# SSD chunk scan: causal masking of the decay matrix moved from the score matmul to the C·B product

A Trainium2 kernel in Tile, reviewed for correctness before it was run.

## The reference

~~~python
import math
import jax, jax.numpy as jnp
from jax import lax
import numpy as np
D_MODEL = 1024
BATCH = 1
SEQ = 1024
DEPTH = 1
MEM_LEN = 256
RMS_EPS = 1e-6
SB_HEADS = 16
SB_HEAD_DIM = 64
SB_WIDTH = SB_HEADS * SB_HEAD_DIM
SB_BLOCK = 128
SSM_EXPAND = 2
SSM_INNER = SSM_EXPAND * D_MODEL
SSM_HEAD_DIM = 64
SSM_HEADS = SSM_INNER // SSM_HEAD_DIM
SSM_GROUPS = 4
SSM_STATE = 128
SSM_CONV = 4
SSM_CHUNK = 128
SSM_CONV_DIM = SSM_INNER + 2 * SSM_GROUPS * SSM_STATE
XA_HEADS = 4
XA_HEAD_DIM = D_MODEL // XA_HEADS
FFN_HIDDEN = ((8 * D_MODEL + 767) // 768) * 256
IN_SIZES = (SB_WIDTH, SB_WIDTH, SB_WIDTH, SSM_INNER, SSM_CONV_DIM, SSM_HEADS, D_MODEL, D_MODEL)
IN_WIDTH = 3 * SB_WIDTH + SSM_INNER + SSM_CONV_DIM + SSM_HEADS + 2 * D_MODEL
kernel_name = "hybrid_stickbreak_ssd_gated_block"
def _split(a, sizes):
    idx = tuple(int(i) for i in np.cumsum(sizes)[:-1])
    return jnp.split(a, idx, axis=-1)
def rms_norm(x, g):
    xf = x.astype(jnp.float32)
    y = xf * lax.rsqrt(jnp.mean(xf * xf, axis=-1, keepdims=True) + RMS_EPS)
    return (y * g.astype(jnp.float32)).astype(x.dtype)
def stick_breaking_attention(q, k, v):
    bsz, seq = q.shape[0], q.shape[1]
    qf = jnp.swapaxes(q.astype(jnp.float32), 1, 2) * (SB_HEAD_DIM ** -0.5)
    kf = jnp.swapaxes(k.astype(jnp.float32), 1, 2)
    vf = jnp.swapaxes(v.astype(jnp.float32), 1, 2)
    outs = []
    for blk in range(seq // SB_BLOCK):
        t0 = blk * SB_BLOCK
        t1 = t0 + SB_BLOCK
        z = jnp.einsum('bhtd,bhsd->bhts', qf[:, :, t0:t1], kf[:, :, :t1])
        causal = jnp.arange(t1)[None, :] < (t0 + jnp.arange(SB_BLOCK))[:, None]
        log_1mb = jnp.where(causal, jax.nn.log_sigmoid(-z), 0.0)
        tail = lax.cumsum(log_1mb, axis=3, reverse=True)
        w = jnp.where(causal, jnp.exp(z + tail), 0.0)
        outs.append(jnp.einsum('bhts,bhsd->bhtd', w, vf[:, :, :t1]))
    o = jnp.concatenate(outs, axis=2)
    return jnp.swapaxes(o, 1, 2).reshape(bsz, seq, SB_WIDTH)
def ssd_chunked(x, dt, a, bm, cm):
    b, l, h, p = x.shape
    g, n = bm.shape[2], bm.shape[3]
    e = h // g
    c = l // SSM_CHUNK
    xc = (x * dt[..., None]).reshape(b, c, SSM_CHUNK, g, e, p)
    a_dt = (dt * a).reshape(b, c, SSM_CHUNK, g, e).transpose(0, 1, 3, 4, 2)
    a_cs = jnp.cumsum(a_dt, axis=-1)
    bc = bm.reshape(b, c, SSM_CHUNK, g, n)
    cc = cm.reshape(b, c, SSM_CHUNK, g, n)
    tril = jnp.tril(jnp.ones((SSM_CHUNK, SSM_CHUNK), dtype=bool))
    decay = jnp.exp(jnp.where(tril, a_cs[..., :, None] - a_cs[..., None, :], -jnp.inf))
    cb = jnp.einsum('bclgn,bcsgn->bcgls', cc, bc)
    y_diag = jnp.einsum('bcgls,bcgels,bcsgep->bclgep', cb, decay, xc)
    decay_to_end = jnp.exp(a_cs[..., -1:] - a_cs)
    states = jnp.einsum('bclgn,bcgel,bclgep->bcgepn', bc, decay_to_end, xc)
    chunk_decay = jnp.exp(a_cs[..., -1])
    def step(prev, inp):
        st, dec = inp
        return prev * dec[..., None, None] + st, prev
    init = jnp.zeros((b, g, e, p, n), dtype=states.dtype)
    _, prev_states = lax.scan(step, init, (jnp.moveaxis(states, 1, 0), jnp.moveaxis(chunk_decay, 1, 0)))
    prev_states = jnp.moveaxis(prev_states, 0, 1)
    y_off = jnp.einsum('bclgn,bcgepn,bcgel->bclgep', cc, prev_states, jnp.exp(a_cs))
    return (y_diag + y_off).reshape(b, l, h, p)
def ssd_branch(z, xbc, dt_raw, conv_w, conv_b, dt_bias, a_log, d_skip, g_norm):
    bsz, seq = xbc.shape[0], xbc.shape[1]
    xbc = lax.conv_general_dilated(
        xbc, conv_w[:, None, :].astype(xbc.dtype), window_strides=(1,),
        padding=[(SSM_CONV - 1, 0)], dimension_numbers=('NWC', 'WIO', 'NWC'),
        feature_group_count=SSM_CONV_DIM)
    xbc = jax.nn.silu(xbc.astype(jnp.float32) + conv_b.astype(jnp.float32))
    xs, bm, cm = _split(xbc, (SSM_INNER, SSM_GROUPS * SSM_STATE, SSM_GROUPS * SSM_STATE))
    dt = jax.nn.softplus(dt_raw.astype(jnp.float32) + dt_bias.astype(jnp.float32))
    a = -jnp.exp(a_log.astype(jnp.float32))
    xh = xs.reshape(bsz, seq, SSM_HEADS, SSM_HEAD_DIM)
    y = ssd_chunked(xh, dt, a,
                    bm.reshape(bsz, seq, SSM_GROUPS, SSM_STATE),
                    cm.reshape(bsz, seq, SSM_GROUPS, SSM_STATE))
    y = y + d_skip.astype(jnp.float32)[:, None] * xh
    y = y.reshape(bsz, seq, SSM_INNER) * jax.nn.silu(z.astype(jnp.float32))
    yg = y.reshape(bsz, seq, SSM_GROUPS, SSM_INNER // SSM_GROUPS)
    yg = yg * lax.rsqrt(jnp.mean(yg * yg, axis=-1, keepdims=True) + RMS_EPS)
    return yg.reshape(bsz, seq, SSM_INNER) * g_norm.astype(jnp.float32)
def memory_cross_attention(h, mem_n, w_xq, w_xkv, w_xo):
    bsz, seq = h.shape[0], h.shape[1]
    q = (h @ w_xq).reshape(bsz, seq, XA_HEADS, XA_HEAD_DIM)
    k, v = _split(mem_n @ w_xkv, (D_MODEL, D_MODEL))
    k = k.reshape(bsz, MEM_LEN, XA_HEADS, XA_HEAD_DIM)
    v = v.reshape(bsz, MEM_LEN, XA_HEADS, XA_HEAD_DIM)
    s = jnp.einsum('bshd,bmhd->bhsm', q.astype(jnp.float32), k.astype(jnp.float32)) * (XA_HEAD_DIM ** -0.5)
    p = jax.nn.softmax(s, axis=-1)
    o = jnp.einsum('bhsm,bmhd->bshd', p, v.astype(jnp.float32)).reshape(bsz, seq, D_MODEL)
    return o.astype(h.dtype) @ w_xo
def swiglu(h, w_gu, w_down):
    gate, up = _split(h @ w_gu, (FFN_HIDDEN, FFN_HIDDEN))
    return (jax.nn.silu(gate) * up) @ w_down
def setup_inputs(seed: int = 0) -> dict:
    key = jax.random.key(seed)
    ks = jax.random.split(key, 32)
    f32 = jnp.float32
    def dense(k, shape, fan_in):
        return jax.random.normal(k, shape, f32) * (fan_in ** -0.5)
    def gain(k, shape):
        return 1.0 + 0.02 * jax.random.normal(k, shape, f32)
    dt0 = jnp.exp(jax.random.uniform(ks[5], (DEPTH, SSM_HEADS), f32,
                                     minval=math.log(1e-3), maxval=math.log(1e-1)))
    dt_bias = dt0 + jnp.log(-jnp.expm1(-dt0))
    a_log = jnp.log(jax.random.uniform(ks[6], (DEPTH, SSM_HEADS), f32, minval=1.0, maxval=16.0))
    return {
        "x": jax.random.normal(ks[0], (BATCH, SEQ, D_MODEL), f32),
        "mem": jax.random.normal(ks[1], (BATCH, MEM_LEN, D_MODEL), f32),
        "g_pre_mix": gain(ks[2], (DEPTH, D_MODEL)),
        "w_in": dense(ks[3], (DEPTH, D_MODEL, IN_WIDTH), D_MODEL),
        "conv_w": dense(ks[4], (DEPTH, SSM_CONV, SSM_CONV_DIM), SSM_CONV),
        "conv_b": 0.01 * jax.random.normal(ks[7], (DEPTH, SSM_CONV_DIM), f32),
        "dt_bias": dt_bias,
        "a_log": a_log,
        "d_skip": 1.0 + 0.1 * jax.random.normal(ks[8], (DEPTH, SSM_HEADS), f32),
        "g_ssm_norm": gain(ks[9], (DEPTH, SSM_INNER)),
        "w_br_att": dense(ks[10], (DEPTH, SB_WIDTH, D_MODEL), SB_WIDTH),
        "w_br_ssm": dense(ks[11], (DEPTH, SSM_INNER, D_MODEL), SSM_INNER),
        "w_mix_out": dense(ks[12], (DEPTH, D_MODEL, D_MODEL), D_MODEL),
        "g_post_mix": gain(ks[13], (DEPTH, D_MODEL)),
        "g_pre_xa": gain(ks[14], (DEPTH, D_MODEL)),
        "g_mem": gain(ks[15], (DEPTH, D_MODEL)),
        "w_xq": dense(ks[16], (DEPTH, D_MODEL, D_MODEL), D_MODEL),
        "w_xkv": dense(ks[17], (DEPTH, D_MODEL, 2 * D_MODEL), D_MODEL),
        "w_xo": dense(ks[18], (DEPTH, D_MODEL, D_MODEL), D_MODEL),
        "g_post_xa": gain(ks[19], (DEPTH, D_MODEL)),
        "g_pre_ffn": gain(ks[20], (DEPTH, D_MODEL)),
        "w_gu": dense(ks[21], (DEPTH, D_MODEL, 2 * FFN_HIDDEN), D_MODEL),
        "w_down": dense(ks[22], (DEPTH, FFN_HIDDEN, D_MODEL), FFN_HIDDEN),
        "g_post_ffn": gain(ks[23], (DEPTH, D_MODEL)),
    }
def reference(x, mem, g_pre_mix, w_in, conv_w, conv_b, dt_bias, a_log, d_skip, g_ssm_norm,
              w_br_att, w_br_ssm, w_mix_out, g_post_mix, g_pre_xa, g_mem, w_xq, w_xkv, w_xo,
              g_post_xa, g_pre_ffn, w_gu, w_down, g_post_ffn):
    bsz, seq = x.shape[0], x.shape[1]
    for l in range(DEPTH):
        h = rms_norm(x, g_pre_mix[l])
        q, k, v, z, xbc, dt_raw, ga, gs = _split(h @ w_in[l], IN_SIZES)
        o_att = stick_breaking_attention(
            q.reshape(bsz, seq, SB_HEADS, SB_HEAD_DIM),
            k.reshape(bsz, seq, SB_HEADS, SB_HEAD_DIM),
            v.reshape(bsz, seq, SB_HEADS, SB_HEAD_DIM)).astype(x.dtype)
        o_ssm = ssd_branch(z, xbc, dt_raw, conv_w[l], conv_b[l], dt_bias[l], a_log[l],
                           d_skip[l], g_ssm_norm[l]).astype(x.dtype)
        merged = jax.nn.sigmoid(ga) * (o_att @ w_br_att[l]) + jax.nn.sigmoid(gs) * (o_ssm @ w_br_ssm[l])
        x = x + rms_norm(merged @ w_mix_out[l], g_post_mix[l])
        h = rms_norm(x, g_pre_xa[l])
        mem_n = rms_norm(mem, g_mem[l])
        x = x + rms_norm(memory_cross_attention(h, mem_n, w_xq[l], w_xkv[l], w_xo[l]), g_post_xa[l])
        h = rms_norm(x, g_pre_ffn[l])
        x = x + rms_norm(swiglu(h, w_gu[l], w_down[l]), g_post_ffn[l])
    return x
_drawn_inputs = setup_inputs
def setup_inputs(seed=0):
    import zlib
    import numpy as np
    out = dict(_drawn_inputs(seed))
    spreads = {}
    factors = {'conv_b': 6.044,
     'g_ssm_norm': 4.316,
     'g_post_mix': 3.446,
     'g_pre_xa': 4.465,
     'g_mem': 3.002,
     'g_post_xa': 12.957,
     'g_pre_ffn': 11.753,
     'g_post_ffn': 23.603}
    for name, (base, spread) in spreads.items():
        noise = np.random.default_rng([zlib.crc32(name.encode()), seed]).standard_normal(out[name].shape)
        drawn = base * np.exp(spread * noise) if base else spread * noise
        out[name] = __import__('jax').numpy.asarray(drawn.astype(out[name].dtype))
    for name, factor in factors.items():
        out[name] = (out[name] * factor).astype(out[name].dtype)
    return out
~~~

## The kernel before

This version passed the check below.

Parts that the change does not touch are left out, as marked.

~~~python
from contextlib import ExitStack
import concourse.bass as bass
import concourse.tile as tile
from concourse import mybir
from concourse.masks import make_identity
from concourse._compat import with_exitstack
F32 = mybir.dt.float32
F32R = mybir.dt.float32r
BF16 = mybir.dt.bfloat16
AF = mybir.ActivationFunctionType
ALU = mybir.AluOpType
PSUM = bass.MemoryType.PSUM
DRAM = bass.MemoryType.DRAM
P = 128
S = 1024
D = 1024
KT = D // P
NCH = S // P
HALF = 512
EPS = 1e-6
C_Q, C_K, C_V, C_Z = 0, 1024, 2048, 3072
C_X, C_DT, C_GA = 5120, 8192, 8224
NH, HD = 16, 64
NG, GH = 4, 8
FFN = 2816
NF = FFN // P
ML = 256
FILL_LEFT, FILL_RIGHT = 96, 224
@with_exitstack
def hybrid_block(ctx, tc, a, out, dbg=None):
    nc = tc.nc
    V, A, G, T = nc.vector, nc.scalar, nc.gpsimd, nc.tensor
    def pool(stack, name, bufs=1, space=None, side=None):
        kw = {} if space is None else {"space": space}
        if side is not None:
            kw["side"] = side
        if space is not DRAM:
            kw["reuse_waits"] = "tile"
        return stack.enter_context(tc.tile_pool(name=name, bufs=bufs, **kw))
    uid = [0]
    def mk(pl, shape, dt, tag, bufs=None):
        uid[0] += 1
        kw = {} if bufs is None else {"bufs": bufs}
        return pl.tile(shape, dt, tag=tag, name=f"{tag}_{uid[0]}", **kw)
    dram = pool(ctx, "scratch", 1, DRAM)
    def scr(name, shape, dt=F32):
        return dram.tile(shape, dt, tag=name, name=name)
    x_in, w_in = a["x"][0], a["w_in"][0]
    xs_d = [scr(f"xs_d{g}", [S, HALF]) for g in range(NG)]
    zs_d = scr("zs_d", [S, 2048])
    bf_d = scr("bf_d", [NG, P, S])
    cf_d = scr("cf_d", [NG, P, S])
    bt_d = [scr(f"bt_d{g}", [S, P]) for g in range(NG)]
    v_d = scr("v_d", [S + 1, D])
    g_d = scr("g_d", [2 * D, S])
    o_d = scr("o_d", [D, S])
    sum_d = scr("sum_d", [2, 32, S])
    key_d = scr("key_d", [2, 32, S])
    end_d = scr("end_d", [1, NCH, 32])
    dt_d = scr("dt_d", [32, S])
    hb_d = [scr(f"hb_d{i}", [P, 4, HALF]) for i in range(2)]
    kT_d = scr("kT_d", [P, KT, ML])
    vx_d = scr("vx_d", [ML, D])
    gu_d = scr("gu_d", [FFN, S])
    x2_d = scr("x2_d", [S, D])
    x3_d = scr("x3_d", [S, D])
    u_d = scr("u_d", [4, P, HALF])
    turn = [0]
    def hi_sb(o, i, eng=None):
        if eng is None:
            turn[0] += 1
            eng = "pa"[turn[0] % 2]
        if eng == "p":
            G.tensor_scalar(o, i, 1.0, 0.0, ALU.mult, ALU.add)
        elif eng == "v":
            V.tensor_copy(o, i)
        else:
            A.activation(o, i, AF.Copy)
    def lo_of(o, i, hi, eng=V):
        eng.tensor_tensor(o, i, hi.bitcast(F32), ALU.subtract)
    def mm3(ps, sh, sl, mh, ml, start, stop):
        first = T.matmul(ps, sh, mh, start=start, stop=False)
        T.matmul(ps, sh, ml, start=False, stop=False)
        T.matmul(ps, sl, mh, start=False, stop=stop)
        return first
    def load_split(wp, src, shape, rb=3, eng=None):
        raw = mk(wp, shape, F32, "wraw", bufs=rb)
        nc.sync.dma_start(raw, src)
        hi = mk(wp, shape, F32R, "whi")
        lo = mk(wp, shape, F32R, "wlo")
        hi_sb(hi, raw, eng)
        lo_of(lo, raw, hi)
        return hi, lo
    def colblock(w, c0, n=P):
        return w[:, c0:c0 + n].rearrange("(k p) f -> p k f", p=P)
    cp = pool(ctx, "const")
    ident = mk(cp, [P, P], F32, "ident")
    make_identity(nc, ident)
    rows = {"conv_b": 0, "g_ssm_norm": 24}
    prmT = mk(cp, [P, 256], F32, "prmT")
    def columns(pp, tag, sp, stag):
        both = mk(sp, [P, 4, P], F32, stag)
        prm = [both[:, i] for i in range(2)]
        G.memset(both[:, 0:2], 0.0)
        nc.sync.dma_start(prm[0][0:96, :], a["conv_w"][0].rearrange("t (f p) -> (t f) p", p=P))
        for nm, n in (("conv_b", 24), ("g_ssm_norm", 16)):
            nc.sync.dma_start(prm[1][rows[nm]:rows[nm] + n, :], a[nm][0].rearrange("(f p) -> f p", p=P))
        for i, t in enumerate(prm):
            ps = mk(pp, [P, 4, P], F32, tag)[:, 0]
            T.transpose(ps, t, ident)
            A.activation(prmT[:, i * P:(i + 1) * P], ps, AF.Copy)
        nc.sync.dma_start(dsk, a["d_skip"][0].partition_broadcast(P))
    def pcol(nm, k):
        c = P + rows[nm] + k
        return prmT[:, c:c + 1]
    def cw(t, f):
        return prmT[:, t * 24 + f:t * 24 + f + 1]
    dsk = mk(cp, [P, 32], F32, "dsk")
    mhalf = mk(cp, [P, 1], F32, "mhalf")
# ... lines 120 to 134 left out
    def pre_norm(psp, xt, yt, gbc, outs):
# ... lines 136 to 138 left out
        for kh, (hi, lo) in enumerate(outs):
            pt = mk(psp, [P, 4, P], F32, "tr")
            for k in range(4):
                T.transpose(pt[:, k, :], yt[:, (kh * 4 + k) * P:(kh * 4 + k + 1) * P], ident)
            A.activation(hi, pt, AF.Copy)
            V.tensor_tensor(lo, pt, hi.bitcast(F32), ALU.subtract)
# ... lines 145 to 148 left out
    def winograd_weights(rawp, sfp, swp, loads, pool_ops=0):
# ... lines 150 to 154 left out
        a11, a21, a12, a22 = r0[:, :, 0], r0[:, :, 1], r1[:, :, 0], r1[:, :, 1]
        s1, s2, s3, s4 = [mk(pl, [P, 4, P], F32, "sf") for pl in (sfp[0], sfp[0], sfp[0], sfp[1])]
        G.tensor_tensor(s1, a21, a22, ALU.add)
        G.tensor_tensor(s2, s1, a11, ALU.subtract)
        G.tensor_tensor(s3, a11, a21, ALU.subtract)
        G.tensor_tensor(s4, a12, s2, ALU.subtract)
        ws = []
        both = {}
        for i in ((6, 0, 1, 2, 3, 4, 5) if pool_ops else range(7)):
            both[i] = mk(swp, [P, 2, 4, P], F32R, "sw")
        for i, t in enumerate((a11, s1, s2, a12, s3, s4, a22)):
            w = both[i][:, 0], both[i][:, 1]
            on_pool = i < pool_ops
# ... lines 168 to 171 left out
    def issue_behind(ins, mark):
        tc.add_manual_dep(ins.ins, mark.ins.name,
# ... lines 174 to 179 left out
    def winograd_pair(psp, ws, hb, y):
# ... lines 181 to 194 left out
        V.tensor_tensor(y[0][1], y[0][1], pc_, ALU.add)
        acc3(pa_, wa22, hb["t4"], False, True)
        return pa_
    HB = ("b11", "b21", "b22", "t1")
    HT = ("t2", "t3", "t4")
    LATE_GATES = 4
    with ExitStack() as pa:
# ... lines 202 to 220 left out
        def product(ps, ts, nm, first, last):
            bh, bl = hb[nm]
            def step(k):
                def run():
# ... lines 225 to 229 left out
                    for c in range(4):
                        cs = slice(c * P, (c + 1) * P)
                        T.matmul(ps[c], bh[:, k, cs], wh, start=first and k == 0, stop=False, skip_group_check=True)
                        T.matmul(ps[c], bh[:, k, cs], wl, start=False, stop=False, skip_group_check=True)
                        T.matmul(ps[c], bl[:, k, cs], wh, start=False, stop=last and k == 3, skip_group_check=True)
                return run
            return [step(k) for k in range(4)]
# ... lines 237 to 242 left out
        with ExitStack() as p1:
            tt = pool(p1, "tcomb", 6)
            ep = pool(p1, "early", 4)
            bt = pool(p1, "b12t", 1)
            mp = pool(p1, "memp")
# ... lines 248 to 271 left out
            def turned(yt, kh):
                pt = mk(psp, [P, 4, P], F32, "tr")
                for k in range(4):
                    T.transpose(pt[:, k, :], yt[:, (kh * 4 + k) * P:(kh * 4 + k + 1) * P], ident)
                return pt
            def put(nm, c, t, eng=V):
# ... lines 278 to 294 left out
            def second_half(c):
                cs = slice(c * P, (c + 1) * P)
                x12, x22 = turned(xts[c + 4], 0), turned(xts[c + 4], 1)
                b11, b21 = [[t[:, :, cs].bitcast(F32) for t in hb[nm]] for nm in ("b11", "b21")]
                t1, t2, t3, t4_ = [mk(tt, [P, 4, P], F32, "tc") for _ in range(4)]
                A.activation(t3, x12, AF.Copy)
# ... lines 301 to 305 left out
                for i in range(2):
                    nc.sync.dma_start(hb_d[i][:, :, cs], q12[i].bitcast(F32))
                V.tensor_tensor(t3, x22, t3, ALU.subtract)
                V.tensor_tensor(t2, x22, t1, ALU.subtract)
# ... lines 310 to 314 left out
                put("t3", c, t3, G)
                put("t4", c, t4_, G)
                return lambda: dt_raw(c + 4, (q12, q22))
            def v_out(c, i, x, to):
# ... lines 319 to 326 left out
            def u_away(ps):
                for c in range(4):
                    t = mk(ep, [P, HALF], F32, "early")
                    A.activation(t, ps[c], AF.Copy)
                    nc.sync.dma_start(u_d[c], t)
            us = []
            def ahead(c0, out_, keep):
# ... lines 334 to 339 left out
                def step(i):
                    def run():
# ... lines 342 to 346 left out
                        if i == 7:
                            for c in range(4):
                                out_(c, 0, st["ps"][c], mk(ep, [P, HALF], F32, "early"))
                    return run
                return load, [step(i) for i in range(8)]
# ... lines 352 to 381 left out
        with ExitStack() as p1:
# ... lines 383 to 402 left out
            def token_major(j, c0, put, i0, early=False):
# ... lines 404 to 425 left out
                E_ = V if j == 0 else G
# ... lines 427 to 435 left out
                if not early:
                    times(pa_, b12_, "b21", False, True)
                s4 = b12_
                both(lambda q: G.tensor_tensor(s4[q], b12_[q], s2[q], ALU.subtract))
                for c in range(4):
                    V.tensor_tensor(u[c], u[c], pb_[c], ALU.add)
# ... lines 442 to 449 left out
                for c in range(4):
                    w.append(mk(kp, [P, HALF], F32, "zk"))
                    V.tensor_tensor(w[c], u[c], pb_[c], ALU.add)
                times(pb_, s4, "b22", False, True)
                for c in range(4):
                    V.tensor_tensor(w[c], w[c], pa_[c], ALU.add)
                    put(c + 4, i0 + 1, w[c])
                times(pa_, b22_, "t4", False, True)
                for c in range(4):
                    x = mk(kp, [P, HALF], F32, "zk")
# ... lines 460 to 475 left out
        with ExitStack() as p1:
            rp = pool(p1, "xraw", 3, side="right")
            sfp = pool(p1, "xsf", 3, side="right"), pool(p1, "xsf4", 1, side="right")
            swp = pool(p1, "xsw", 9)
            t4 = pool(p1, "t4b", 6)
            t2 = pool(p1, "t2c", 2)
            dts = mk(pool(p1, "dts"), [P, 2, S // 4], F32, "dts")
# ... lines 483 to 489 left out
            def tail(f, acc):
                dst = xs_d[f // 4][:, (f % 4) * P:(f % 4 + 1) * P] if f < 16 else bt_d[f - 16]
                for half in range(2):
                    pt = mk(ps1, [P, HALF], F32, "tr")
                    for c in range(4):
                        cc = half * 4 + c
                        T.transpose(pt[:, c * P:(c + 1) * P], acc[:, cc * P:(cc + 1) * P], ident)
                    st = mk(t2, [P, HALF], F32, "b2")
                    A.activation(st, pt, AF.Copy)
                    nc.sync.dma_start(dst[half * HALF:(half + 1) * HALF].rearrange("(c p) f -> p c f", p=P),
                                      st.rearrange("p (c f) -> p c f", f=P))
            def conv(f, y):
                acc = mk(t4, [P, S], F32, "b4")
                A.activation(acc, y, AF.Identity, scale=cw(3, f), bias=pcol("conv_b", f))
                for sh in (1, 2, 3):
# ... lines 505 to 516 left out
            def pair(c0, f, fin, npool):
                ws = winograd_weights(rp, sfp, swp, adjacent(c0), npool)
                y = [mk(t4, [P, S], F32, "b4") for _ in range(2)]
                ys = [[t[:, 0:HALF], t[:, HALF:S]] for t in y]
                p = winograd_pair(psp, ws, hb, ys)
# ... lines 522 to 532 left out
            def dt_chain():
                aneg = mk(cp, [P, 1], F32, "aneg")
                for q in range(4):
                    nc.sync.dma_start(aneg[q * 32:(q + 1) * 32], a["a_log"][0].unsqueeze(1))
                A.activation(aneg, aneg, AF.Exp)
                QT = S // 4
                da, db = [mk(t4, [P, S], F32, "b4") for _ in range(2)]
                u, e, rc, q_ = [da[:, i * QT:(i + 1) * QT] for i in range(4)]
                keep = db[:, 0:QT]
                dtb = mk(cp, [P, 1], F32, "dtb")
                for q in range(4):
                    nc.sync.dma_start(u[q * 32:(q + 1) * 32], dt_d[:, q * QT:(q + 1) * QT])
                    nc.sync.dma_start(dtb[q * 32:(q + 1) * 32], a["dt_bias"][0].unsqueeze(1))
                V.tensor_scalar(u, u, dtb, None, ALU.add)
                V.scalar_tensor_tensor(e, u, -1.0, u, ALU.mult, ALU.max)
# ... lines 548 to 575 left out
            def dt_columns():
                for i, dst in enumerate((dtm, acm)):
                    src = dts[:, i]
                    ps = mk(ps1, [P, HALF], F32, "tr")
                    for j in range(2):
                        T.transpose(ps[:, j * P:(j + 1) * P], src[:, j * P:(j + 1) * P], ident)
                        V.tensor_copy(dst.rearrange("p (q j) h -> p j q h", j=2)[:, j],
                                      ps[:, j * P:(j + 1) * P].rearrange("p (q h) -> p q h", h=32))
# ... lines 584 to 605 left out
        with ExitStack() as p2:
# ... lines 607 to 618 left out
            V.memset(mask, 0.0)
            G.affine_select(mask[:, S - P:], mask[:, S - P:], [[-1, P]], ALU.is_gt, 1.0, base=0, channel_multiplier=1)
            marks = []
            PIN = 8
            FQ = 1
# ... lines 624 to 688 left out
            def scores(h, half, tb, ns_):
                def run():
# ... lines 691 to 694 left out
                    L = (b + 1) * P
# ... lines 696 to 706 left out
            LAG = 3
            def values(h, half, ns_):
                st = {}
                ni = 4 * (half + 1)
                def tr(i):
                    t0 = max(0, i - 4 * half)
                    pt = mk(pst, [P, HALF], F32, "tr")
                    for tb in range(t0, 4):
                        T.transpose(pt[:, tb * P:(tb + 1) * P], ns_[tb][:, i * P:(i + 1) * P], ident)
                    wh = mk(wt, [P, HALF], F32R, "wth")
                    wl = mk(wt, [P, HALF], F32R, "wtl")
                    A.activation(wh[:, t0 * P:], pt[:, t0 * P:], AF.Identity, bias=mone)
                    V.scalar_tensor_tensor(wl[:, t0 * P:], pt[:, t0 * P:], -1.0, wh[:, t0 * P:].bitcast(F32), ALU.add, ALU.subtract)
                    st[i] = (wh, wl, t0 * P)
                def av(i):
                    if i == 0:
                        st["po"] = mk(psv, [P, HALF], F32, "av")
                    po, vt = st["po"], heads[h]["v"]
                    wh, wl, off = st[i]
                    T.matmul(po[:, off:], vt[:, i, :], wh[:, off:], start=i == 0, stop=False)
                    marks.append(T.matmul(po[:, off:], vt[:, i, :], wl[:, off:], start=False, stop=i == ni - 1))
                    if i == ni - 1:
                        hp, j = h // 2, h % 2
                        if (hp, half) not in ots:
                            ots[hp, half] = mk(t2, [P, HALF], F32, "oT")
                        o = ots[hp, half]
                        tmp = mk(t2, [P, HALF], F32, "gt")[0:HD]
                        A.activation(tmp, po[HD:P], AF.Copy)
                        V.tensor_tensor(o[j * HD:(j + 1) * HD], po[0:HD], tmp, ALU.add)
                        if j == 1:
                            nc.sync.dma_start(o_d[hp * P:(hp + 1) * P, half * HALF:(half + 1) * HALF], o)
                def step(i):
                    def run():
                        if i < ni:
                            tr(i)
                        if i >= LAG:
                            av(i - LAG)
                    return run
                return [step(i) for i in range(ni + LAG)]
            def interleave(*lists):
                items = []
                for n, (l, a0, a1) in enumerate(lists):
                    for i, f in enumerate(l):
                        items.append((a0 + (a1 - a0) * (i + 0.5) / len(l), n, f))
                for _, _, f in sorted(items, key=lambda t: t[:2]):
                    f()
            def qk_quanta(hp):
                if hp >= NH // 2:
                    return [[]] * 4
                q, k = qk_proj(hp)
                n = KT // FQ + 1
                return [q[:n], q[n:] + k[:1], k[1:n], k[n:]]
            for q in qk_quanta(0):
                for f in q:
                    f()
            NM = 2 * NH
            ns_ = {m: [] for m in range(NM)}
            nxt = qk_quanta(1)
            interleave(([scores(0, 0, tb, ns_[0]) for tb in range(4)], 0, 0.7), (nxt[0], 0, 1))
            late = [f for gi in range(16 - LATE_GATES, 16) for f in gate_proj(gi)]
            for m in range(NM):
                h, half = m // 2, m % 2
                hp, r = m // 4, m % 4
                s1 = [scores((m + 1) // 2, (m + 1) % 2, tb, ns_[m + 1]) for tb in range(4)] if m + 1 < NM else []
                if r == 3:
                    nxt = qk_quanta(hp + 2)
                dn = nxt[(r + 1) % 4]
                if m >= NM - 5:
                    n = -(-len(late) // (NM - m))
                    dn, late = late[:n], late[n:]
                interleave((values(h, half, ns_[m]), 0, 1), (s1, 0, 0.7), (dn, 0, 1))
    accp = pool(ctx, "a8", 4)
    acc_ = [mk(accp, [P, 2, S], F32, "a8") for _ in range(4)]
    acc = [acc_[f // 2][:, f % 2, :] for f in range(KT)]
    with ExitStack() as p3:
        AHEAD = 2
        gb = pool(p3, "gbs", 2)
        sm = pool(p3, "smp", 2)
        t4 = pool(p3, "s4p", 3)
        t2 = pool(p3, "s2p", 9)
        ep = pool(p3, "exps", 1)
        wp = pool(p3, "w3", 2)
        ot = pool(p3, "ots", 2)
        ps = pool(p3, "ps3", 1, PSUM)
        def bc(t, c, g, n=HD):
            return t[:, c, g * GH:(g + 1) * GH].unsqueeze(2).to_broadcast([P, GH, n])
        def v3(t, n=HD):
            return t.rearrange("p (h d) -> p h d", d=n)
        grp = {}
        chk = {}
        four = {}
        identr = mk(ep, [P, P], F32R, "identr")
        V.tensor_copy(identr, ident)
        bar = mk(ep, [P, 4, P], F32R, "bar")
        tri = mk(t4, [P, GH, P], F32, "s4")
        G.memset(tri, 0.0)
        G.affine_select(tri, tri, [[0, GH], [1, P]], ALU.is_ge, -(2.0 ** 120), base=0, channel_multiplier=-1)
        V.tensor_copy(bar, tri[:, 0:4, :])
        NROW = 2
        HEADS, ONES = (0, 32), 64
        colrows = [mk(ep, [P, GH, P], F32R, f"colrows{i}") for i in range(NROW)]
        keyrows = [mk(ep, [P, HALF], F32R, f"keyrows{i}") for i in range(2)]
        for t in colrows + keyrows:
            G.memset(t.bitcast(F32), 0.0)
        for t in colrows:
            for r in HEADS:
                V.tensor_copy(t[r:r + GH], ident[r:r + GH, r:r + GH].unsqueeze(2).to_broadcast([GH, GH, P]))
        for t in keyrows:
            G.memset(t[ONES:ONES + 2].bitcast(F32), 1.0)
        def open_four(g, q):
            cols = slice(q * HALF, (q + 1) * HALF)
            d = four[g, q] = {}
            d["keys"] = keyrows[(2 * g + q) % 2]
            for j in range(2):
                nc.sync.dma_start(d["keys"][HEADS[j]:HEADS[j] + GH].bitcast(F32), key_d[j, g * GH:(g + 1) * GH, cols])
            bfm = d["bfm"] = mk(sm, [P, HALF], F32, "bfm", bufs=1)
            nc.sync.dma_start(bfm, bf_d[g][:, cols])
            cfm = d["cfm"] = mk(sm, [P, HALF], F32, "cfm", bufs=1)
            nc.sync.dma_start(cfm, cf_d[g][:, cols])
            btm = mk(sm, [P, 4, P], F32, "btm", bufs=1)
            nc.sync.dma_start(btm, bt_d[g][cols, :].rearrange("(c p) n -> p c n", p=P))
            bh = d["bh"] = mk(sm, [P, 4, P], F32R, "bh")
            bl = d["bl"] = mk(sm, [P, 4, P], F32R, "bl")
            hi_sb(bh, btm, "a")
            lo_of(bl, btm, bh)
            ch = d["ch"] = mk(sm, [P, HALF], F32R, "ch")
            cl = d["cl"] = mk(sm, [P, HALF], F32R, "cl")
            hi_sb(ch, cfm, "a")
            lo_of(cl, cfm, ch)
            pm = mk(ps, [P, 4, P], F32, "dec", bufs=2)
            for ci in range(4):
                cs = slice(ci * P, (ci + 1) * P)
                T.matmul(pm[:, ci, :], bfm[:, cs], cfm[:, cs], start=True, stop=True)
            cb = d["cb"] = mk(sm, [P, 4, P], F32, "cb")
            A.activation(cb, pm, AF.Copy)
        def prep(n):
            g, c = divmod(n, NCH)
            q, ci = divmod(c, 4)
            if c == 0:
                grp[g] = {}
            if ci == 0:
                open_four(g, q)
            f4 = four[g, q]
            cs = slice(ci * P, (ci + 1) * P)
            d = chk[n] = {}
            rows_ = slice(c * P, (c + 1) * P)
            cr = colrows[n % NROW]
            for j in range(2):
                nc.sync.dma_start(cr[ONES + j:ONES + j + 1].bitcast(F32), sum_d[j:j + 1, g * GH:(g + 1) * GH, rows_])
            xs = d["xs"] = mk(t2, [P, HALF], F32, "s2")
            nc.sync.dma_start(xs, xs_d[g][rows_, :])
            seg = d["seg"] = mk(t4, [P, GH, P], F32, "s4")
            for j in range(2):
                hs = slice(4 * j, 4 * j + 4)
                pe = mk(ps, [P, 4, P], F32, "dec", bufs=2)
                T.matmul(pe, identr, bar, start=True, stop=False)
                T.matmul(pe, f4["keys"][:, cs], cr[:, hs, :], start=False, stop=True)
                A.activation(seg[:, hs, :], pe, AF.Exp)
            V.tensor_tensor(seg, seg, f4["cb"][:, ci, :].unsqueeze(1).to_broadcast([P, GH, P]), ALU.mult)
            d["ch"], d["cl"] = f4["ch"][:, cs], f4["cl"][:, cs]
            if c < NCH - 1:
                d["bh"], d["bl"] = f4["bh"][:, ci, :], f4["bl"][:, ci, :]
                xw = mk(t2, [P, HALF], F32, "s2")
                G.tensor_tensor(v3(xw), v3(xs), bc(wm, c, g), ALU.mult)
                xwh = d["xwh"] = mk(t2, [P, HALF], F32R, "s2r", bufs=4)
                xwl = d["xwl"] = mk(t2, [P, HALF], F32R, "s2r", bufs=4)
                hi_sb(xwh, xw, "a")
                lo_of(xwl, xw, xwh)
        def states(n):
            g, c = divmod(n, NCH)
            d, gd = chk[n], grp[g]
            if c == NCH - 1:
                return
            pst_ = mk(ps, [P, HALF], F32, "pst")
            marks.append(mm3(pst_, d["bh"], d["bl"], d["xwh"], d["xwl"], True, True))
            state = mk(gb, [P, HALF], F32, "state")
            if c == 0:
                A.activation(state, pst_, AF.Copy)
            else:
                G.tensor_tensor(v3(state), v3(gd["state"]), bc(cdm, c, g), ALU.mult)
                V.tensor_tensor(state, state, pst_, ALU.add)
            gd["state"] = state
            sth = mk(gb, [P, HALF], F32R, "sth")
            stl = mk(gb, [P, HALF], F32R, "stl")
            hi_sb(sth, state, "a")
            lo_of(stl, state, sth)
            gd["st", c + 1] = (sth, stl)
        def outp(n):
            g, c = divmod(n, NCH)
            d, gd = chk[n], grp[g]
            rows_ = slice(c * P, (c + 1) * P)
            seg, xs = d["seg"], d["xs"]
            zs = mk(t2, [P, HALF], F32, "s2")
            nc.sync.dma_start(zs, zs_d[rows_, g * HALF:(g + 1) * HALF])
            y = mk(t2, [P, HALF], F32, "s2")
            G.tensor_tensor(v3(y), v3(xs), dsk[:, g * GH:(g + 1) * GH].unsqueeze(2).to_broadcast([P, GH, HD]), ALU.mult)
            if c > 0:
                po = mk(ps, [P, HALF], F32, "po")
                mm3(po, d["ch"], d["cl"], *gd["st", c], True, True)
                yo = mk(t2, [P, HALF], F32, "s2")
                V.tensor_tensor(v3(yo), v3(po), bc(eam, c, g), ALU.mult)
                G.tensor_tensor(y, y, yo, ALU.add)
            pd = mk(ps, [P, HALF], F32, "pd")
            for h in range(GH - 1, -1, -1):
                hs = slice(max(0, h * HD - 32), (h + 1) * HD)
                ins = T.matmul(pd[:, hs], seg[:, h, :], xs[:, hs], start=True, stop=True)
                if h == GH - 1:
                    marks.append(ins)
            V.tensor_tensor(y, y, pd, ALU.add)
            V.tensor_tensor(y, y, zs, ALU.mult)
            junk = mk(t2, [P, HALF], BF16, "junk", bufs=1)
            ms = mk(stats, [P, 1], F32, "ms")
            A.activation(junk, y, AF.Square, scale=float(HALF) ** -0.5, accum_out=ms)
            A.activation(y, y, AF.Copy, scale=rstd_of(ms))
            d["y"] = y
        def flip(n):
            g, c = divmod(n, NCH)
            half, ci = divmod(c, 4)
            gd = grp[g]
            if ci == 0:
                gd["oh", half] = mk(ot, [P, 4, HALF], F32R, "oth")
                gd["ol", half] = mk(ot, [P, 4, HALF], F32R, "otl")
            y = chk[n]["y"]
            pt = mk(ps, [P, 4, P], F32, "ptr")
            for k in range(4):
                T.transpose(pt[:, k, :], y[:, k * P:(k + 1) * P], ident)
            sl = slice(ci * P, (ci + 1) * P)
            oh = gd["oh", half][:, :, sl]
            A.activation(oh, pt, AF.Copy)
            V.tensor_tensor(gd["ol", half][:, :, sl], pt, oh.bitcast(F32), ALU.subtract)
        def halves():
            return mk(wp, [P, 4, 2, HALF], F32R, "bw")
        brw = {}
        def branch_load(g, fh, kk):
            if (g, fh) not in brw:
                brw[g, fh] = halves()
            w = brw[g, fh]
            raw = mk(wp, [P, 2, HALF], F32, "wraw", bufs=3)
            r0 = g * HALF + kk * 2 * P
            nc.sync.dma_start(raw, a["w_br_ssm"][0][r0:r0 + 2 * P, fh * HALF:(fh + 1) * HALF].rearrange("(k p) f -> p k f", p=P))
            for j in range(2):
                k = 2 * kk + j
                gain = pcol("g_ssm_norm", g * 4 + k)
                A.activation(w[:, k, 0], raw[:, j], AF.Copy, scale=gain)
                V.scalar_tensor_tensor(w[:, k, 1], raw[:, j], gain, w[:, k, 0].bitcast(F32), ALU.mult, ALU.subtract)
        def branch(g, half, f):
            oh, ol = grp[g]["oh", half], grp[g]["ol", half]
            sl = slice(half * HALF, (half + 1) * HALF)
            w = brw[g, f // 4]
# ... lines 956 to 969 left out
        def memory(m):
# ... lines 971 to 975 left out
            for kh in range(2):
                pt = mk(ps, [P, 4, P], F32, "mm", bufs=2)
                for k in range(4):
                    T.transpose(pt[:, k, :], xt[:, (kh * 4 + k) * P:(kh * 4 + k + 1) * P], ident)
                ks, cs = slice(kh * 4, kh * 4 + 4), slice(m * P, (m + 1) * P)
                A.activation(mh[:, ks, cs], pt, AF.Copy)
                V.tensor_tensor(mlo[:, ks, cs], pt, mh[:, ks, cs].bitcast(F32), ALU.subtract)
        def mem_quanta():
            st = {"n": 0}
# ... lines 985 to 1047 left out
        NQ = len(mq)
# ... lines 1049 to 1051 left out
        MEM_SPAN = 8
        NN = NG * NCH
# ... lines 1054 to 1136 left out
    AFTER_M, AFTER_O = 5, 5
    marks = []
    def out_proj(half, act, w, t4, psp, x_src, x_dst, gpost, gpre, nxt):
        wh, wl = w
        for ci in range(4):
            c = half * 4 + ci
            cs = slice(ci * P, (ci + 1) * P)
            xt = mk(t4, [P, D], F32, "x4")
            nc.sync.dma_start(xt, x_src[c * P:(c + 1) * P, :])
            pb = mk(psp, [P, D], F32, "p2")
            for k in range(KT):
                ah, al = act[k // 4]
                for n in range(2):
                    ns = slice(n * HALF, (n + 1) * HALF)
                    mm3(pb[:, ns], ah[:, k % 4, cs], al[:, k % 4, cs], wh[k][:, ns], wl[k][:, ns], k == 0, k == KT - 1)
            yt = mk(t4, [P, D], F32, "x4")
            ms = mk(stats, [P, 1], F32, "ms")
            order = [A.activation(yt, pb, AF.Square, scale=D ** -0.5, accum_out=ms)]
# ... lines 1155 to 1158 left out
            marks.append(order)
            pre_norm(psp, xt, yt, gpre, [(hi[:, :, cs], lo[:, :, cs]) for hi, lo in nxt])
    px = ExitStack()
    h2 = pool(px, "h2", 8)
    wq = pool(px, "wq", 2)
    xt4 = ExitStack()
    t4 = pool(xt4, "t4x", 3)
    psx = ExitStack()
    psp = pool(psx, "psx", 2, PSUM)
# ... lines 1168 to 1188 left out
    with ExitStack() as q1:
# ... lines 1190 to 1199 left out
        hx = [quad(accp, "a8")]
        out_proj(0, mg[0], wmix, t4, psp, x_in, x2_d, gpost, gpre, hx[0])
        hx.append(quad(h2, "h2"))
        out_proj(1, mg[1], wmix, t4, psp, x_in, x2_d, gpost, gpre, hx[1])
        with behind(marks[AFTER_M]):
            wqs = [wq_load(wbig, "wraw", colblock(a["w_xq"][0], f * P), 2, "a") for f in range(2)]
    pre = [proj(wqs[f], hx[0]) for f in range(2)]
    x1.close()
    with ExitStack() as q2:
# ... lines 1209 to 1222 left out
        for f in range(KT):
            held[f] = wqs[f] if f < 2 else wq_load(t4, "x4", colblock(a["w_xq"][0], f * P))
            if f >= 2:
                query(f, 0)
# ... lines 1227 to 1230 left out
        def soft(c):
# ... lines 1232 to 1242 left out
            V.reciprocal(sm_, sm_)
            V.tensor_tensor(pt, pt, sm_.unsqueeze(2).to_broadcast([P, 4, ML]), ALU.mult)
        pT = {}
        def turn_(half, h):
            for mt in range(2):
                pt = mk(psp, [P, HALF], F32, "tr")
                for ci in range(4):
                    T.transpose(pt[:, ci * P:(ci + 1) * P], prob[half * 4 + ci][:, h, mt * P:(mt + 1) * P], ident)
                hi, lo = mk(pp, [P, HALF], F32R, "pTh"), mk(pp, [P, HALF], F32R, "pTl")
                A.activation(hi, pt, AF.Copy)
# ... lines 1253 to 1268 left out
        for m in range(2):
            t = mk(t4, [P, D], F32, "x4")
            nc.sync.dma_start(t, vx_d[m * P:(m + 1) * P, :])
            vh.append(mk(wq, [P, D], F32R, "qhi"))
# ... lines 1273 to 1283 left out
    with ExitStack() as q3:
# ... lines 1285 to 1288 left out
        hf = [quad(accp, "a8")]
        out_proj(0, ox[0], wxo, t4, psp, x2_d, x3_d, gpost, gpre, hf[0])
        hf.append(quad(h2, "h2"))
        out_proj(1, ox[1], wxo, t4, psp, x2_d, x3_d, gpost, gpre, hf[1])
        with behind(marks[NCH + AFTER_O]):
            wgu = [wq_load(wbig, "wraw", colblock(a["w_gu"][0], c0), 2, "a") for c0 in (0, FFN)]
# ... lines 1295 to 1298 left out
    NSTD = 2
# ... lines 1300 to 1302 left out
    with ExitStack() as q4:
# ... lines 1304 to 1344 left out
        for k in range(4):
            x21, x = whole(b21, k, V), whole(t2_, k, V)
            V.tensor_tensor(x21, x21, x, ALU.subtract)
            split(x21, t4n, k)
        hw = dict(b11=b11, b21=b21, b22=b22, t1=t1, t2=t2_, t3=t3, t4=t4n)
        def strassen(f):
            def loads(r, kh):
# ... lines 1352 to 1360 left out
    with q6, ExitStack() as q5:
        NB, NO, NS = 4, 6, 5
# ... lines 1363 to 1392 left out
        for c in range(NCH):
            cs = slice(c * P, (c + 1) * P)
            if c % 4 == 0:
                b2 = [banks(), banks()]
            for n in range(2):
                ns = slice(n * HALF, (n + 1) * HALF)
                pd = b2[n][c % 4]
                mm3(pd, o0[0][0][:, cs], o0[0][1][:, cs], o0[1][0][:, ns], o0[1][1][:, ns], True, True)
                A.activation(yac[c][:, ns], pd, AF.Copy)
        def group(fs, first):
# ... lines 1403 to 1420 left out
            E_ = V if first else G
# ... lines 1422 to 1460 left out
            def product(ps, nm, start, stop, into):
                ops = [operands(i, nm) for i in range(len(fs))]
                n = len(fs)
                ci = [(c, i) for c in range(4) for i in range(n)]
                if nm == "1":
                    ci.sort(key=lambda t: t[1])
                for c, i in ci:
                    o, cs = ops[i], slice(c * P, (c + 1) * P)
                    st, sp = start and i == 0, stop and i == n - 1
                    T.matmul(ps[c], o[:, 0, 0, cs], o[:, 0, 1], start=st, stop=False, skip_group_check=True)
                    T.matmul(ps[c], o[:, 0, 0, cs], o[:, 1, 1], start=False, stop=False, skip_group_check=True)
                    T.matmul(ps[c], o[:, 1, 0, cs], o[:, 0, 1], start=False, stop=sp, skip_group_check=True)
                    if i == n - 1:
                        for r, j in into:
# ... lines 1475 to 1499 left out
        for c in range(NCH):
            cs = slice(c * P, (c + 1) * P)
            if c % 4 == 0:
                b2 = [banks(), banks()]
# ... lines 1504 to 1508 left out
            for n in range(2):
                ns = slice(n * HALF, (n + 1) * HALF)
                pd = b2[n][c % 4]
                for i, (gt, wd) in enumerate(ops):
                    mm3(pd, gt[0][:, cs], gt[1][:, cs], wd[0][:, ns], wd[1][:, ns], i == 0, i == len(fs) - 1)
                V.tensor_tensor(yac[c][:, ns], yac[c][:, ns], pd, ALU.add)
                if n == 0:
# ... lines 1516 to 1530 left out
_INS = ["x", "mem", "g_pre_mix", "w_in", "conv_w", "conv_b", "dt_bias", "a_log", "d_skip", "g_ssm_norm",
        "w_br_att", "w_br_ssm", "w_mix_out", "g_post_mix", "g_pre_xa", "g_mem", "w_xq", "w_xkv", "w_xo",
        "g_post_xa", "g_pre_ffn", "w_gu", "w_down", "g_post_ffn"]
def kernel(**inputs):
# ... lines 1535 to 1541 left out
    for name in _INS:
        v = _np.ascontiguousarray(inputs[name])
        arrays[f"in_{name}_dram"] = v
        args[name] = nc.dram_tensor(f"in_{name}_dram", v.shape, _mybir.dt.from_np(v.dtype), kind="ExternalInput").ap()
    out = nc.dram_tensor("out_0_dram", (1, S, D), F32, kind="ExternalOutput").ap()
# ... lines 1547 to 1551 left out
~~~

## The change

The intra-chunk decay tile `seg` needs zeros above the causal diagonal. Previously an extra float32r matmul of the identity against a triangular tile of -2^120 seeded each `pe` bank, so that the exponential underflowed there. This version zeroes the forbidden half of `cb` once per four chunks with an `affine_select`, and drops the seeding matmul and its constants. The decay is capped at `BIG` in the same VectorE instruction that multiplies it by `cb`, so that a large exponential against a masked zero still yields zero.

~~~diff
--- before.py
+++ after.py
@@ -25,8 +25,9 @@
 FFN = 2816
 NF = FFN // P
 ML = 256
 FILL_LEFT, FILL_RIGHT = 96, 224
+BIG = 3.0e38
 @with_exitstack
 def hybrid_block(ctx, tc, a, out, dbg=None):
     nc = tc.nc
     V, A, G, T = nc.vector, nc.scalar, nc.gpsimd, nc.tensor
@@ -794,15 +795,8 @@
             return t.rearrange("p (h d) -> p h d", d=n)
         grp = {}
         chk = {}
         four = {}
-        identr = mk(ep, [P, P], F32R, "identr")
-        V.tensor_copy(identr, ident)
-        bar = mk(ep, [P, 4, P], F32R, "bar")
-        tri = mk(t4, [P, GH, P], F32, "s4")
-        G.memset(tri, 0.0)
-        G.affine_select(tri, tri, [[0, GH], [1, P]], ALU.is_ge, -(2.0 ** 120), base=0, channel_multiplier=-1)
-        V.tensor_copy(bar, tri[:, 0:4, :])
         NROW = 2
         HEADS, ONES = (0, 32), 64
         colrows = [mk(ep, [P, GH, P], F32R, f"colrows{i}") for i in range(NROW)]
         keyrows = [mk(ep, [P, HALF], F32R, f"keyrows{i}") for i in range(2)]
@@ -838,8 +832,9 @@
                 cs = slice(ci * P, (ci + 1) * P)
                 T.matmul(pm[:, ci, :], bfm[:, cs], cfm[:, cs], start=True, stop=True)
             cb = d["cb"] = mk(sm, [P, 4, P], F32, "cb")
             A.activation(cb, pm, AF.Copy)
+            G.affine_select(cb, cb, [[0, 4], [1, P]], ALU.is_ge, 0.0, base=0, channel_multiplier=-1)
         def prep(n):
             g, c = divmod(n, NCH)
             q, ci = divmod(c, 4)
             if c == 0:
@@ -858,12 +853,11 @@
             seg = d["seg"] = mk(t4, [P, GH, P], F32, "s4")
             for j in range(2):
                 hs = slice(4 * j, 4 * j + 4)
                 pe = mk(ps, [P, 4, P], F32, "dec", bufs=2)
-                T.matmul(pe, identr, bar, start=True, stop=False)
-                T.matmul(pe, f4["keys"][:, cs], cr[:, hs, :], start=False, stop=True)
+                T.matmul(pe, f4["keys"][:, cs], cr[:, hs, :], start=True, stop=True)
                 A.activation(seg[:, hs, :], pe, AF.Exp)
-            V.tensor_tensor(seg, seg, f4["cb"][:, ci, :].unsqueeze(1).to_broadcast([P, GH, P]), ALU.mult)
+            V.scalar_tensor_tensor(seg, seg, BIG, f4["cb"][:, ci, :].unsqueeze(1).to_broadcast([P, GH, P]), ALU.min, ALU.mult)
             d["ch"], d["cl"] = f4["ch"][:, cs], f4["cl"][:, cs]
             if c < NCH - 1:
                 d["bh"], d["bl"] = f4["bh"][:, ci, :], f4["bl"][:, ci, :]
                 xw = mk(t2, [P, HALF], F32, "s2")
~~~

## The check

The check is the build for the chip, then a run in the instruction-level simulator with its race detector on. The run must end, and the outputs must be finite and agree with the reference within bounds. The ways it can end:

A. it passes
B. a data race: two accesses to the same memory (SBUF, PSUM or DRAM) that nothing orders, a PSUM bank conflict among them
C. a semaphore race: a wait that different increments can meet, or an increment or clear that is not ordered with a wait and can change what the wait sees
D. deadlock or hang: instructions wait on each other for ever, whether the build finds the cycle, the simulator stops, or the run times out
E. NaN or inf turns up in an output or on the way
F. wrong values: finite, but they differ from the reference by more than the check allows
G. a read of memory that was never written or still holds another tile's data, or an access out of bounds
H. the build refuses the kernel: no space, an operand or instruction that the hardware rules do not allow, or a check of the builder such as low-precision accumulation
I. the chip stops the program with an error

## The review, before the run

**Mask orientation.** `T.matmul(pm[:, ci, :], bfm[:, cs], cfm[:, cs])` puts key position s on partitions and query position l on the free axis. `G.affine_select(cb, cb, [[0, 4], [1, P]], ALU.is_ge, 0.0, base=0, channel_multiplier=-1)` keeps l - s >= 0, diagonal included. That is the predicate the removed `tri` used, and the zero-step outer dimension repeats it for all four chunks. Safe.

**Ordering of `cb`.** ScalarE writes it, GpSimd rewrites it in place, and VectorE reads it in four `prep` calls. These are tracked accesses to one tile, so Tile supplies the waits. `cb` is in SBUF, so GpSimd may touch it. The tag `cb` has two slots in the pool `sm`, and each is released after its four VectorE readers. No new slot cycle appears.

**PSUM group.** `pe` now takes one matmul with `start=True, stop=True`. It covers all 512 columns on 128 partitions, exactly one bank, so nothing depends on the removed seed. Tag `dec` keeps its two buffers.

**Matmul operands.** `keyrows` and `colrows` are memset over all 128 partitions before rows are filled, so no contraction row is unwritten. Their dtypes and DMAs are unchanged.

**Removed tiles.** `identr`, `bar` and `tri` have no other use in the code shown. Space shrinks, and one early `s4` allocation disappears. No pressure or deadlock follows.

**New VectorE operation.** `V.scalar_tensor_tensor(seg, seg, BIG, ..., ALU.min, ALU.mult)` computes min(seg, 3e38) * cb. The argument order matches other calls in the file. 3.0e38 is below the fp32 maximum of about 3.4e38. Both SBUF inputs start at partition 0. The in-place output matches its input element for element.

**Numerics, allowed half.** The exponent there is at most zero up to rounding, so the decay is about 1 or less. The cap has no effect, and the product is as before.

**Numerics, forbidden half.** This is the place that deserves the least trust. `A.activation(seg[:, hs, :], pe, AF.Exp)` now sees a_cs[l] - a_cs[s] with l < s, a positive sum of up to 127 terms dt·|a|. Previously -2^120 swamped it and Exp gave 0.

The inputs give |a| uniform in 1..16 and dt = softplus(dt_raw + dt_bias). `dt_bias` encodes dt0 log-uniform in 1e-3..1e-1, and dt_raw has roughly unit variance. The mean dt is therefore about 1.5 times dt0.

- At dt0 = 0.1 and |a| = 16, one step is about 2.4 and 127 steps about 300.
- At dt0 = 0.06 and |a| = 10, one step is about 0.9 and 127 steps about 115.
- fp32 exp overflows above 88.7.

A head overflows once |a|·dt0 passes roughly 0.45. That is around one head in seven, so several of the 32 heads. Long spans in those heads put +inf into `seg`, in most chunks.

The cap is applied after the exponential. It turns inf into 3e38, and 3e38 * 0 = 0, so the final algebra is right and no inf * 0 forms. However, the ScalarE instruction itself has already written inf to SBUF. The Trainium skill's page on ScalarE activation tables describes a high-saturation branch for large inputs but promises no finite result for Exp. A simulator computing plain fp32 exp yields inf, and a run that requires finite instruction results stops there, before the min executes. Clamping `pe` to at most zero before the exponential would have avoided this.

If intermediate infinities are tolerated, every other item above closes and the version passes. Nothing in the code shown settles which holds, so the forecast rests on the certain overflow.

Chances: A 38, B 1, C 1, D 1, E 54, F 2, G 1, H 2, I 0.

Forecast: E.

## The result

The version produced NaN or inf.

~~~text
NonfiniteError: dt.float32@dec_2069_10150_set:[[512, 128], [1, 512]]_acted has 1681 nonfinite elements, 2.56500244140625%
~~~

## The repair

A later version passed the same check. Against the failing version:

~~~diff
--- before.py
+++ after.py
@@ -20,19 +20,19 @@
 EPS = 1e-6
 C_Q, C_K, C_V, C_Z = 0, 1024, 2048, 3072
 C_X, C_DT, C_GA = 5120, 8192, 8224
 NH, HD = 16, 64
 NG, GH = 4, 8
 FFN = 2816
 NF = FFN // P
 ML = 256
 FILL_LEFT, FILL_RIGHT = 96, 224
-BIG = 3.0e38
+BIG, FAR = 3.0e38, -(2.0 ** 120)
 @with_exitstack
 def hybrid_block(ctx, tc, a, out, dbg=None):
     nc = tc.nc
     V, A, G, T = nc.vector, nc.scalar, nc.gpsimd, nc.tensor
     def pool(stack, name, bufs=1, space=None, side=None):
         kw = {} if space is None else {"space": space}
         if side is not None:
             kw["side"] = side
         if space is not DRAM:
@@ -794,24 +794,29 @@
         def v3(t, n=HD):
             return t.rearrange("p (h d) -> p h d", d=n)
         grp = {}
         chk = {}
         four = {}
         NROW = 2
         HEADS, ONES = (0, 32), 64
         colrows = [mk(ep, [P, GH, P], F32R, f"colrows{i}") for i in range(NROW)]
         keyrows = [mk(ep, [P, HALF], F32R, f"keyrows{i}") for i in range(2)]
-        for t in colrows + keyrows:
-            G.memset(t.bitcast(F32), 0.0)
         for t in colrows:
+            V.tensor_scalar(t, ident.unsqueeze(1).to_broadcast([P, GH, P]), FAR, None, ALU.mult)
+            for r, n in ((0, GH), (32, GH), (ONES, 2)):
+                V.tensor_scalar(t[:, :, r:r + n], ident[:, r + n:r + n + 1].unsqueeze(1).to_broadcast([P, GH, n]), FAR, None, ALU.mult)
             for r in HEADS:
                 V.tensor_copy(t[r:r + GH], ident[r:r + GH, r:r + GH].unsqueeze(2).to_broadcast([GH, GH, P]))
+        u = mk(sm, [P, 4, P], F32, "cb")
+        G.memset(u, 1.0)
+        G.affine_select(u, u, [[0, 4], [1, P]], ALU.is_gt, 0.0, base=0, channel_multiplier=-1)
         for t in keyrows:
+            V.tensor_copy(t, u.rearrange("p c i -> p (c i)"))
             G.memset(t[ONES:ONES + 2].bitcast(F32), 1.0)
         def open_four(g, q):
             cols = slice(q * HALF, (q + 1) * HALF)
             d = four[g, q] = {}
             d["keys"] = keyrows[(2 * g + q) % 2]
             for j in range(2):
                 nc.sync.dma_start(d["keys"][HEADS[j]:HEADS[j] + GH].bitcast(F32), key_d[j, g * GH:(g + 1) * GH, cols])
             bfm = d["bfm"] = mk(sm, [P, HALF], F32, "bfm", bufs=1)
             nc.sync.dma_start(bfm, bf_d[g][:, cols])
~~~

## Which parts matter

Each of these was run through the same check:

- only the part of the repair at lines 29 to 29 (from `BIG = 3.0e38`) of the failing version: produced NaN or inf, as before

## Why

**The fault.** The failing version removed the masking term from the exponent and moved it behind the exponential. Before the change, `T.matmul(pe, identr, bar, start=True, stop=False)` placed -2^120 at every forbidden pair of `pe`, so Exp gave 0 there. Afterwards `pe` held only `T.matmul(pe, f4["keys"][:, cs], cr[:, hs, :], start=True, stop=True)`.

At a forbidden pair, key s later than query l, that sum is a_cs[l] - a_cs[s] plus log dt[s]. The log dt term must be there because `outp` multiplies `seg` by `xs` without dt, while the reference multiplies by x·dt. The difference of sums is positive and grows with s - l. This reading comes from the reference, `outp` and the removed `tri`; the code that fills `key_d` and `sum_d` is left out.

**Order of events.**
1. The matmul leaves large finite positive exponents at long spans of the forbidden triangle in fast heads.
2. `A.activation(seg[:, hs, :], pe, AF.Exp)` raises them. Above about 88.7 an fp32 exponential is infinite. A head averaging a little over 0.7 per token reaches that at span 127, and faster heads reach it sooner.
3. The check stops on that activation result, before `V.scalar_tensor_tensor(seg, seg, BIG, ...)` can cap it.

**The message.** The tile carries the tag `dec`, and `_acted` fits an activation result. The tag also serves `pm`, but `pm` goes through `AF.Copy` of ordinary products, so the Exp is the remaining reader in the code shown.

The access covers 128 × 512 = 65536 elements, and 1681 of them are 2.565 percent. Such a tile holds four heads with 8128 forbidden pairs each, 32512 in all, so about 5 percent of those overflowed. That suits long spans in a few fast heads. If all 1681 lay in one head, they would be the spans from roughly 70 up.

**The repair.** It puts the barrier back into the exponent without a second matmul, using spare contraction rows of the same one.
- `colrows` gets FAR = -2^120 at row l, column l, from `ident` times FAR.
- `keyrows` starts as `u`, which is 1 where s > row. `u` repeats for four chunks because `keys` is sliced by `cs`.
- In a column l whose own row is free, their product adds FAR exactly where s > l, and Exp gives 0.

Rows 0–7, 32–39 and 64–65 are occupied by heads and sums. Their columns borrow row 8, 40 or 66, through `ident[:, r + n:r + n + 1]`. For those columns FAR applies only where s > r + n.

This leaves 36 + 36 + 3 = 75 pairs per head without a barrier, at spans of at most 8. At about 2.4 per token, the review's mean for the steepest head, eight steps give about 19, far from overflow. The unchanged `affine_select` on `cb` zeroes those pairs, so it is still needed.

**Cure or silence.** This is a cure: the large exponents no longer reach Exp. The run of line 29 alone, the constant FAR with no user, failed as before, so the working part is the second hunk. Within it, the barrier writes to `colrows` and `u` in `keyrows` belong together. Dropping the old memsets only follows from both tiles now being written in full.

**Not settled.** The message does not give group, chunk or heads, nor how many tiles overflowed. Whether the `BIG` cap still does anything after the repair was not run. Restoring the old seeding matmul in front of the new masking was not run either.

## On a chip

Probably only the checker objects: if Exp delivers +inf or a huge finite value, the code's min with 3.0e38 and the exact zero in `cb` still give 0. The Trainium skill's page on ScalarE activation tables says large inputs take a high-saturation cubic but does not give its result for Exp. Nothing shown settles the chip's actual value, and a NaN there could do harm.

## The review in hindsight

The review named the cause and forecast E. The deciding step was to ask what Exp sees once the barrier is gone, then to put dt and |a| from the inputs into the span: "The cap is applied after the exponential", so "the ScalarE instruction itself has already written inf to SBUF". The message, an activation result on a `dec` tile, is exactly that place.

One number is slightly high. With the review's own threshold of 0.45 for |a|·dt0, |a| uniform in 1..16 and dt0 log-uniform, about one head in eight passes it, not one in seven. This does not affect the conclusion. "In most chunks" is not confirmed by the run, which stopped at one tile.

The proposed clamp of `pe` before Exp was not run. At zero it would give wrong values wherever a dt[s] above 1 lifts an allowed exponent above zero; the review's "at most zero" for the allowed half leaves out the log dt term. The repair that passed spends spare contraction rows instead.

## What to carry to other kernels

When a mask moves from before an exponential to after it, compute the largest exponent the unmasked positions can now reach, using the real input ranges and the longest span. A min followed by a multiply by zero behind the exponential can make the algebra right and still leave inf in the intermediate result, which this check rejects. Unused contraction rows of an existing matmul can carry the barrier at no extra matmul. Any columns they cannot cover exactly need a bounded exponent and a second mask.
